# A change to a kernel

A Trainium2 kernel in raw Bass. Each change is traced through the code before it is run; then its result is given, and at the end why.

## The inputs

From the reference program:

~~~python
D_MODEL = 1024
BATCH = 1
SEQ = 256
DEPTH = 1
HEAD_DIM = 64
N_HEADS_MIX = D_MODEL // HEAD_DIM
N_FOX = N_HEADS_MIX // 2
N_MOBA = N_HEADS_MIX - N_FOX
FOX_W = N_FOX * HEAD_DIM
MOBA_W = N_MOBA * HEAD_DIM
IN_COLS = 3 * FOX_W + N_FOX + 3 * MOBA_W
FOX_Q_BLOCK = 128
MOBA_BLOCK = 256
MOBA_TOPK = 3
MOBA_Q_CHUNK = 16
N_BUCKETS = 32
MAX_DISTANCE = 128
N_MEM = 256
N_CROSS_HEADS = 4
CROSS_HEAD_DIM = D_MODEL // N_CROSS_HEADS
N_EXPERTS = 32
TOP_K = 4
D_EXPERT = D_MODEL
SWIGLU_LIMIT = 7.0
SWIGLU_ALPHA = 1.702
EXPERT_BLOCK = 128
DEEPNORM_ALPHA = (2 * DEPTH) ** 0.25
DEEPNORM_BETA = (8 * DEPTH) ** -0.25
LN_EPS = 1e-5
kernel_name = "fox_moba_hymba_deepnorm_moe"
_drawn_inputs = setup_inputs
def setup_inputs(seed: int = 0) -> dict:
    key = jax.random.key(seed)
    ks = jax.random.split(key, 24)
    D, L, F, E = D_MODEL, DEPTH, D_EXPERT, N_EXPERTS
    beta = DEEPNORM_BETA
    def nrm(k, shape, scale):
        return jax.random.normal(k, shape, jnp.float32) * scale
    col_scale = jnp.concatenate([
        jnp.ones((2 * FOX_W,), jnp.float32), jnp.full((FOX_W,), beta, jnp.float32),
        jnp.ones((N_FOX + 2 * MOBA_W,), jnp.float32), jnp.full((MOBA_W,), beta, jnp.float32)])
    return {
        "x": nrm(ks[0], (BATCH, SEQ, D), 1.0),
        "mem": nrm(ks[1], (BATCH, N_MEM, D), 1.0),
        "w_in": nrm(ks[2], (L, D, IN_COLS), D ** -0.5) * col_scale,
        "b_forget": 3.0 + nrm(ks[3], (L, N_FOX), 1.0),
        "w_mix_out": nrm(ks[4], (L, D, D), beta * D ** -0.5),
        "rel_bias": nrm(ks[5], (N_BUCKETS, N_MOBA), 0.5),
        "ln1_g": 1.0 + nrm(ks[6], (L, D), 0.02),
        "ln1_b": nrm(ks[7], (L, D), 0.02),
        "w_cq": nrm(ks[8], (L, D, D), D ** -0.5),
        "w_ck": nrm(ks[9], (L, D, D), D ** -0.5),
        "w_cv": nrm(ks[10], (L, D, D), beta * D ** -0.5),
        "w_co": nrm(ks[11], (L, D, D), beta * D ** -0.5),
        "ln2_g": 1.0 + nrm(ks[12], (L, D), 0.02),
        "ln2_b": nrm(ks[13], (L, D), 0.02),
        "w_router": nrm(ks[14], (L, D, E), D ** -0.5),
        "b_router": nrm(ks[15], (L, E), 0.01),
        "w_gate_up": nrm(ks[16], (L, E, D, 2 * F), beta * D ** -0.5),
        "b_gate_up": nrm(ks[17], (L, E, 2 * F), 0.01),
        "w_down": nrm(ks[18], (L, E, F, D), beta * F ** -0.5),
        "b_down": nrm(ks[19], (L, E, D), 0.01),
        "ln3_g": 1.0 + nrm(ks[20], (L, D), 0.02),
        "ln3_b": nrm(ks[21], (L, D), 0.02),
    }
def setup_inputs(seed=0):
    import zlib
    import numpy as np
    out = dict(_drawn_inputs(seed))
    spreads = {}
    factors = {'rel_bias': 2.713,
     'b_router': 20.811,
     'b_gate_up': 26.391,
     'b_down': 8.0,
     'ln3_g': 8.725,
     'ln3_b': 8.12}
    for name, (base, spread) in spreads.items():
        noise = np.random.default_rng([zlib.crc32(name.encode()), seed]).standard_normal(out[name].shape)
        drawn = base * np.exp(spread * noise) if base else spread * noise
        out[name] = __import__('jax').numpy.asarray(drawn.astype(out[name].dtype))
    for name, factor in factors.items():
        out[name] = (out[name] * factor).astype(out[name].dtype)
    return out
~~~

## The kernel

This version passes the check below. Parts that the changes do not touch are left out, as marked.

~~~python
import math
from contextlib import ExitStack
import numpy as np
import concourse.bass as bass
from concourse import mybir
P = 128
D = 1024
T = 256
TT = T // P
KD = D // P
HD = 64
NFOX = 8
# ... lines 13 to 19 left out
NE = 32
F = D
TOPK = 4
# ... lines 23 to 27 left out
HALF = 512
CAP = 64
# ... lines 30 to 32 left out
MAXX = (T * TOPK) // CAP
NSTEP = NE + MAXX + 2
C_ID = 0
C_AID = C_ID + P
C_TRI = C_AID + P
# ... lines 38 to 50 left out
BASE_PAIR = 6
GROUPS = ["qf", "kf", "vf", "qm", "km", "vm", "ck0", "ck1", "cv0", "wo0",
          "wo1", "cv1", "cq0", "cq1", "co0", "co1"]
GSLOTS = 6
# ... lines 55 to 61 stand in the diff
        return n
    big = exact + int(np.float32(math.log(n / exact)) / np.float32(math.log(MAXDIST / exact)) * (NBUCKETS - exact))
    return min(big, NBUCKETS - 1)
def constants():
# ... lines 66 to 68 left out
    c[:, C_AID:C_AID + P] = np.eye(P) * ALPHA
# ... lines 70 to 131 left out
def hybrid_layer(nc, x, mem, w_in, b_forget, w_mix_out, rel_bias, ln1_g, ln1_b, w_cq, w_ck, w_cv, w_co,
# ... lines 133 to 140 left out
    with ctx:
        ctx.enter_context(nc.allow_non_contiguous_dma("rows of weights, skewed and broadcast rows"))
        def sb(name, shape, dt=f32):
            return ctx.enter_context(nc.sbuf_tensor(name, shape, dt))
        def sem(name):
            return ctx.enter_context(nc.semaphore(name))
        ring = sb("ring", [P, NSLOT, SLOT])
# ... lines 148 to 159 stand in the diff
        PT = sb("PT", [P, 2, 512])
        NCt = sb("NCt", [P, 2, 3 * P])
        lncol = sb("lncol", [P, 4, KD])
        wf = sb("wf", [P, KD, NFOX])
# ... lines 164 to 171 left out
        mv = sb("mv", [P, 3, TT, 2])
        rstd = sb("rstd", [P, 3, TT, 2])
        wr = sb("wr", [P, KD, NE])
# ... lines 175 to 188 left out
        rsb = PT[:, 0, TT * TOPK * NE:HALF].rearrange("p (t c) -> p t c", t=TT)
        gbw = NCt[:, :, :].rearrange("p a b -> p (a b)")[:, 0:512].rearrange("p (s k e) -> p s k e", s=2, k=KD)
# ... lines 191 to 196 left out
        Pq = sb("Pq", [NQ, MAXX])
        ctl = sb("ctl", [1, MAXX + 1], i32)
        lng = [reg_a[:, 0:1024], x_nat[:, 0, :], x_nat[:, 0, :]]
        lnb = [reg_a[:, 1024:2048], x_nat[:, 1, :], x_nat[:, 1, :]]
        t5row = L[0:NMOBA, 0, 0:3 * P]
        after = L[:, :, :].rearrange("p a b -> p (a b)")
        flat_v = reg_v[:, :, :].rearrange("p t d -> p (t d)")
        rep = K[:, C_MASK:C_MASK + 384].rearrange("p (j t q) -> p j t q", j=2, t=TT)
# ... lines 205 to 209 left out
        fz = PT[0:NFOX, :, :].rearrange("p a b -> p (a b)").rearrange("p (i t) -> p i t", i=4)
        t5t = reg_a[:, :].rearrange("p (h s) -> p h s", h=NMOBA)
# ... lines 212 to 217 stand in the diff
        kT = reg_k[:, :].rearrange("p (i t) -> p i t", i=NH // 2)
        qcT = reg_q[:, 0:2048].rearrange("p (i t) -> p i t", i=KD)
        xgT = PT[:, :, :].rearrange("p a b -> p (a b)").rearrange("p (k c) -> p k c", k=KD)
# ... lines 221 to 224 left out
        ocT = reg_k[:, :].rearrange("p (k t) -> p k t", k=KD)
        oT = reg_q[:, 2048:4096].rearrange("p (k t) -> p k t", k=KD)
        ysb = flat_v[:, 512:1536].rearrange("p (i n) -> p i n", i=2)
        rT = after[:, 0:1024].rearrange("p (k t) -> p k t", k=KD)
# ... lines 229 to 234 stand in the diff
        gate_ps, up_ps, xy_ps, tr_ps = bank[0], bank[1], bank[2], bank[3]
        acc = [[bank[4], bank[5]], [bank[6], bank[7]]]
# ... lines 237 to 270 left out
        nmr_ready, xn_ready, gained2 = sem("nmr_ready"), sem("xn_ready"), sem("gained2")
        gained2_dve = sem("gained2_dve")
        x2_pool, x2_dve = sem("x2_pool"), sem("x2_dve")
# ... lines 274 to 283 left out
        gate_up_in = [sem(f"gate_up_in{c}") for c in range(2)]
        gate_up_half_in = [sem(f"gate_up_half_in{c}") for c in range(2)]
        down_in = [sem(f"down_in{c}") for c in range(2)]
        chunks_used = sem("chunks_used")
# ... lines 288 to 292 left out
        gu_done, gu_read = sem("gu_done"), sem("gu_read")
        g_ready, sig_ready, gs_ready, h_ready = sem("g_ready"), sem("sig_ready"), sem("gs_ready"), sem("h_ready")
        hT_done, hT_sb = sem("hT_done"), sem("hT_sb")
        y_done, y_sb = sem("y_done"), sem("y_sb")
        sgT_done, sgT_sb = sem("sgT_done"), sem("sgT_sb")
# ... lines 298 to 305 left out
        def wait_filled(eng, name):
            b, n = JOB[name]
            eng.wait_ge(filled[b], n + 1)
# ... lines 309 to 317 left out
        def group_tile(g):
            s = GROUPS.index(g) % GSLOTS
            return ring[:, s, :].rearrange("p (k n) -> p k n", n=HALF)
# ... lines 321 to 326 left out
        def group_source(g):
# ... lines 328 to 330 left out
            else:
                w = {"ck": w_ck, "cv": w_cv, "wo": w_mix_out, "cq": w_cq, "co": w_co}[g[:2]][0]
                w = w[:, int(g[2]) * HALF:(int(g[2]) + 1) * HALF]
            return w.rearrange("(k p) n -> p k n", p=P)
        def gate_up_source(e, c, rows=slice(0, GUJ)):
            w = w_gate_up[0][bass.ds(e, 1), c * GUJ * P:(c + 1) * GUJ * P, :]
            return w.rearrange("o (p j) n -> p (o j) n", p=P)[:, rows, :]
# ... lines 338 to 357 stand in the diff
            def load_small(g):
                if g == "qf":
                    sp.dma_start(K[:, 0:P], consts[:, 0:P]).then_inc(ident_in, 16)
# ... lines 361 to 364 left out
                elif g == "kf":
                    sp.dma_start(K[:, P:NCONST], consts[:, P:NCONST]).then_inc(const_in, 16)
                    sp.wait_ge(rel_one, 1)
                    sp.dma_start(rel1[0:NBUCKETS, :], rel_bias).then_inc(rel_in, 16)
                elif g == "vf":
                    sp.dma_start(mem_nat, mem[0].rearrange("(t p) d -> p t d", p=P)).then_inc(mem_in, 16)
                elif g == "vm":
# ... lines 372 to 375 left out
            for n, g in enumerate(GROUPS):
                load_small(g)
# ... lines 378 to 460 stand in the diff
                    sp.wait_ge(biased, TT * tt + half + 1)
                    sp.dma_start(out[0, tt * P:(tt + 1) * P, cols], y3[:, tt, cols]).then_inc(stored, 16)
            sp.wait_ge(stored, 16 * TT * 2)
        @block.gpsimd
        def _(pool):
# ... lines 466 to 469 left out
            def normalise(h, wid):
                pool.wait_ge(rsum_ready, h + 1)
                for tt, (a, b) in enumerate(wid):
                    last = nc.gpsimd.tensor_scalar(L[:, h % 4, a:b], L[:, h % 4, a:b],
                                                   rsums[:, h, tt:tt + 1], None, ALU.mult)
                last.then_inc(probs_ready, 1)
            def gain_and_bias(i, dst, tag):
                pool.wait_ge(ln_in[i], 32)
                for tt in range(TT):
                    wait_filled(pool, (tag, tt, 1))
                    nc.gpsimd.tensor_tensor(dst[:, tt, :], dst[:, tt, :], lng[i], ALU.mult).then_inc(gained, 1)
                    pool.wait_ge(gained, TT * i + tt + 1)
                    nc.gpsimd.tensor_tensor(dst[:, tt, :], dst[:, tt, :], lnb[i], ALU.add).then_inc(ln_out, 1)
            for h in range(NH):
                normalise(h, [(0, P), (P, 3 * P)])
            gain_and_bias(0, x1, "x1T")
            pool.wait_ge(lncol_in, 64)
            pool.wait_ge(router_in, 32)
            for i in range(2):
                last = nc.gpsimd.tensor_tensor(gbw[:, i, :, :], wr[:, :, :],
                                               lncol[:, 2 + i, :].rearrange("p (k e) -> p k e", e=1).to_broadcast([P, KD, NE]),
                                               ALU.mult)
            last.then_inc(gw_ready, 1)
            for h in range(NH, NH + NCH):
                normalise(h, [(0, 256), (256, 512)])
            pool.wait_ge(ln_in[1], 32)
# ... lines 496 to 504 stand in the diff
        def _(act):
            steps = [0]
# ... lines 507 to 510 left out
            def load_ln(i, g, b):
                act.dma_start(lng[i], g.to_broadcast([P, D])).then_inc(ln_in[i], 16)
                act.dma_start(lnb[i], b.to_broadcast([P, D])).then_inc(ln_in[i], 16)
            def copy(name, dst, src=None, scale=1.0):
                wait_filled(act, name)
                evac(nc.scalar.activation(dst, B(name)[:, :] if src is None else src, ACT.Copy, scale=scale), name)
# ... lines 517 to 521 left out
            chain(nc.scalar.activation(fz[:, 2, :], fz[:, 1, :], ACT.Exp, scale=-1.0))
# ... lines 523 to 532 left out
            act.dma_start(t5t, bass.AP(t5_dram.tensor, t5_dram.offset, [[1, P], [3 * P, NMOBA], [1, 2 * P]])).then_inc(t5_in, 16)
# ... lines 534 to 571 left out
            def std(i, tt):
                act.wait_ge(var_ready, TT * i + tt + 1)
                nc.scalar.activation(rstd[:, i, tt, 0:1], mv[:, i, tt, 1:2], ACT.Sqrt,
                                     bias=K[:, C_EPS:C_EPS + 1]).then_inc(std_ready, 1)
# ... lines 576 to 606 left out
            nc.scalar.activation(warm[:, 1:2], K[:, C_EPS:C_EPS + 1], ACT.Sqrt)
            for r in range(4):
                act.dma_start(bgu[r * NE:(r + 1) * NE, :], b_gate_up[0][:, r * HALF:(r + 1) * HALF]).then_inc(bgu_in, 16)
# ... lines 610 to 616 stand in the diff
            std(1, 0)
            for half in range(2):
# ... lines 619 to 622 left out
            nc.scalar.activation(warm[:, 2:3], K[:, C_EPS:C_EPS + 1], ACT.Exp)
# ... lines 624 to 627 left out
            nc.scalar.activation(warm[:, 3:4], K[:, C_EPS:C_EPS + 1], ACT.Sigmoid)
            def evac_xgT(half, m):
                act.wait_ge((xgTa_done, xgTb_done)[half], m)
                nc.scalar.activation(xgT[:, 4 * half:4 * half + 4, :],
                                     (xy_ps, tr_ps)[half][:, :].rearrange("p (k c) -> p k c", k=4),
# ... lines 633 to 635 left out
            def pair(p, last=False):
                for i in range(2):
                    act.wait_ge(g_ready, p * 2 + (i + 1))
                    nc.scalar.activation(sig, gbuf, ACT.Sigmoid, scale=SW_ALPHA).then_inc(sig_ready, 1)
                    if i == 0:
                        act.wait_ge(sgT_done, p + 1)
                        nc.scalar.activation(SgT[:, :, :], xy_ps[:, :].rearrange("p (i t) -> p i t", i=2),
                                             ACT.Copy).then_inc(sgT_sb, 1)
                    elif not last:
                        evac_xgT(1, p + 2)
                        evac_xgT(0, p + 2)
                    act.wait_ge(hT_done, p * 2 + (i + 1))
                    nc.scalar.activation(hT, tr_ps[:, :], ACT.Copy).then_inc(hT_sb, 1)
            pair(0)
            act.wait_ge(moe_zeroed, 1)
            act.dma_start(bdn[0:NE, :], b_down[0]).then_inc(bdn_in, 16)
            load_ln(2, ln3_g, ln3_b)
            with act.Fori(1, NE // 2 - 1) as p:
# ... lines 654 to 664 stand in the diff
            act.wait_ge(tile_done, 2)
            for half in range(2):
                last = nc.scalar.activation(y3[:, 1, half * HALF:(half + 1) * HALF], acc[1][half][:, :], ACT.Identity,
                                            accum_out=sums3[:, half:half + 1])
            chain(last)
            chain(nc.scalar.activation(sums3[:, 2:3], sums3[:, 0:1], ACT.Copy, scale=-1.0 / D))
            nc.scalar.activation(sums3[:, 3:4], sums3[:, 1:2], ACT.Identity, scale=-1.0 / D,
                                 bias=sums3[:, 2:3]).then_inc(mean_ready, 1)
            act.wait_ge(mean_ready, 1)
            for half in range(2):
                last = nc.scalar.activation(y3[:, 1, half * HALF:(half + 1) * HALF], acc[1][half][:, :], ACT.Square,
                                            bias=sums3[:, 3:4], accum_out=sums3[:, 4 + half:5 + half])
            chain(last)
            chain(nc.scalar.activation(mv[:, 2, 1, 0:1], sums3[:, 4:5], ACT.Identity, scale=1.0 / D,
                                       bias=K[:, C_EPS:C_EPS + 1]))
            nc.scalar.activation(rstd[:, 2, 1, 0:1], sums3[:, 5:6], ACT.Sqrt, scale=1.0 / D,
                                 bias=mv[:, 2, 1, 0:1]).then_inc(std_ready, 1)
        @block.vector
        def _(dve):
# ... lines 684 to 700 left out
            nc.vector.scalar_tensor_tensor(out=fz[:, 1, :], in0=fz[:, 0, :], scalar=-1.0, in1=fz[:, 0, :],
                                           op0=ALU.mult, op1=ALU.max).then_inc(fz_ready, 1)
# ... lines 703 to 769 left out
            def residual_half(i, src, dst, name, tt, half):
                wait_filled(dve, name)
                cols = slice(half * HALF, (half + 1) * HALF)
# ... lines 773 to 776 left out
            def variance(i, tt):
                nc.vector.bn_aggr(mv[:, i, tt, :], stats[:, i, tt, :, :].rearrange("p a b -> p (a b)")).then_inc(var_ready, 1)
# ... lines 779 to 782 left out
            def residual(i, src, dst, groups, tag):
                for tt in range(TT):
# ... lines 785 to 789 left out
                    for half in range(2):
                        cols = slice(half * HALF, (half + 1) * HALF)
                        nc.vector.tensor_scalar(dst[:, tt, cols], dst[:, tt, cols], mv[:, i, tt, 0:1], rstd[:, i, tt, 1:2],
                                                ALU.subtract, ALU.mult).then_inc(xhat_ready, 1)
# ... lines 794 to 828 left out
            def scaled(tt):
# ... lines 830 to 832 left out
                nc.vector.scalar_tensor_tensor(out=lgb[:, tt, :], in0=gcol[:, :], scalar=nmr[:, tt:tt + 1], in1=brow[:, :],
                                               op0=ALU.mult, op1=ALU.add).then_inc(nmr_ready, 1)
# ... lines 835 to 874 left out
            def places(dst, p, gates, tiles=range(TT)):
                for i in range(2):
                    for tt in tiles:
                        rk = RK[:, tt, bass.ds(p * 2 + i, 1)]
                        if gates:
                            last = nc.vector.tensor_scalar(
                                dst[:, tt, i * P:(i + 1) * P].rearrange("p (h c) -> p h c", h=2),
                                io64.rearrange("p (h c) -> p h c", h=1).to_broadcast([P, 2, CAP]), rk,
                                GT[:, tt, bass.ds(p * 2 + i, 1)], ALU.is_equal, ALU.mult)
# ... lines 884 to 886 left out
            def select(i, step):
                nc.vector.tensor_scalar(bsel[:, i, :], K[:, C_HM:C_HM + P], SEL[:, bass.ds(step, 1)], None,
                                        ALU.mult).then_inc(bsel_ready, 1)
# ... lines 890 to 893 left out
            chain(residual_half(1, x1, x1, ("co1", 1), 1, 1))
            variance(1, 1)
            rT_copy(1)
            scaled(1)
# ... lines 898 to 910 stand in the diff
            nc.vector.tensor_scalar(ntop[:, :], top[:, :, 0], -1.0, None, ALU.mult).then_inc(ntop_ready, 1)
            mask(1)
# ... lines 913 to 918 left out
            for tt in range(TT):
                last = nc.vector.scalar_tensor_tensor(out=E[:, tt, :], in0=E[:, tt, :], scalar=1.0, in1=M[:, tt, :],
                                                      op0=ALU.mult, op1=ALU.mult, accum_out=gsum[:, tt, 0:1])
            chain(last)
            chain(nc.vector.reciprocal(gsum[:, :, 1], gsum[:, :, 0]))
            for tt in range(TT):
                last = nc.vector.tensor_scalar(GT[:, tt, 0:NE], E[:, tt, :], gsum[:, tt, 1:2], None, ALU.mult)
            chain(last)
            def further_blocks():
                dve.wait_ge(tab_done, 1)
                nc.vector.tensor_copy(repT[:, :, :], xy_ps[0:NQ, :].rearrange("p (j t) -> p j t", j=2)).then_inc(tab_sb, 1)
                dve.wait_ge(tab_sb, 1)
                chain(nc.vector.tensor_reduce(out=cand[:, 0:1], in_=repT[:, 0, :], op=ALU.max, axis=AX))
                chain(nc.vector.tensor_scalar(repT[:, 0, :], repT[:, 0, :], K[0:NQ, C_BLK:C_BLK + 1], None, ALU.subtract))
                nc.vector.tensor_scalar(cand[:, 1:2], cand[:, 0:1], K[0:NQ, C_BLK:C_BLK + 1], None, ALU.is_gt).then_inc(cand_ready, 1)
                dve.wait_ge(cand_ready, 1)
                dve.wait_ge(pos_done, 1)
                chain(nc.vector.tensor_copy(cand[:, 2:3], xy_ps[0:NQ, 0:1]))
                nc.vector.tensor_scalar(Pq[:, :], K[0:NQ, C_IO32:C_IO32 + MAXX], cand[:, 2:3], cand[:, 1:2],
                                        ALU.is_equal, ALU.mult).then_inc(pq_ready, 1)
                dve.wait_ge(over_done, 1)
                ov = xy_ps
                for tt in range(TT):
                    nc.vector.tensor_copy(RK[:, tt, NE:NE + MAXX], ov[:, tt * MAXX:(tt + 1) * MAXX])
# ... lines 943 to 949 stand in the diff
            for b in range(XB):
                nc.vector.tensor_copy(rep[:, 0, :, b * NE:(b + 1) * NE], RK[:, :, 0:NE])
                last = nc.vector.tensor_copy(rep[:, 1, :, b * NE:(b + 1) * NE], GT[:, :, 0:NE])
            last.then_inc(rep_ready, 1)
            def pair(p, with_base=False):
                for i in range(2):
                    n1 = p * 2 + (i + 1)
                    dve.wait_ge(gu_done, n1)
                    nc.vector.tensor_scalar(gbuf, gate_ps[:, :], LIMIT, None, ALU.min).then_inc(g_ready, 1)
                    nc.vector.tensor_scalar(ubuf, up_ps[:, :], LIMIT, -LIMIT, ALU.min, ALU.max).then_inc(gu_read, 1)
                    select(i, p * 2 + (i + 2))
                    dve.wait_ge(sig_ready, n1)
                    dve.wait_ge(g_ready, n1)
# ... lines 963 to 969 stand in the diff
                    if i == 0:
                        places(S, p + 1, False).then_inc(s_ready, 1)
                    else:
                        places(Sg, p + 1, True).then_inc(sg_ready, 1)
                    dve.wait_ge(y_done, n1)
                    nc.vector.tensor_copy(ysb[:, i, :], xy_ps[:, :]).then_inc(y_sb, 1)
            with dve.Fori(0, BASE_PAIR) as p:
                pair(p)
# ... lines 978 to 986 stand in the diff
                last = nc.vector.bn_stats(stats[:, 2, 0, half, :], acc[0][half][:, :])
            chain(last)
            nc.vector.bn_aggr(mv[:, 2, 0, :], stats[:, 2, 0, :, :].rearrange("p a b -> p (a b)")).then_inc(var_ready, 1)
            dve.wait_ge(var_ready, TT * 2 + 1)
            dve.wait_ge(ln_in[2], 32)
            def gain(tt, half, mean, op):
                cols = slice(half * HALF, (half + 1) * HALF)
                nc.vector.scalar_tensor_tensor(out=y3[:, tt, cols], in0=acc[tt][half][:, :], scalar=mean,
                                               in1=lng[2][:, cols], op0=op, op1=ALU.mult).then_inc(gained3, 1)
            def scale_and_bias(tt, half):
                cols = slice(half * HALF, (half + 1) * HALF)
                dve.wait_ge(gained3, TT * tt + half + 1)
                nc.vector.scalar_tensor_tensor(out=y3[:, tt, cols], in0=y3[:, tt, cols], scalar=rstd[:, 2, tt, 1:2],
                                               in1=lnb[2][:, cols], op0=ALU.mult, op1=ALU.add).then_inc(biased, 1)
            for half in range(2):
                gain(0, half, mv[:, 2, 0, 0:1], ALU.subtract)
            dve.wait_ge(std_ready, TT * 2 + 1)
            chain(nc.vector.reciprocal(rstd[:, 2, 0, 1:2], rstd[:, 2, 0, 0:1]))
# ... lines 1005 to 1014 left out
        def _(pe):
            mm = nc.tensor.matmul
# ... lines 1017 to 1222 left out
            def router_part(tt, half):
# ... lines 1224 to 1227 left out
                for j in range(4):
                    k = 4 * half + j
                    last = mm(B(name)[j * NE:(j + 1) * NE, 0:P], gbw[:, 0, k, :], rT[:, k, :],
# ... lines 1231 to 1233 left out
            def router(tt):
# ... lines 1235 to 1237 left out
                fill(mm(B(name)[:, 0:NE], rsb[:, tt, :], K[:, C_STK:C_STK + NE], start=True, stop=True), name)
            def rank(tt):
                name = ("rank", tt)
                wait_bank(pe, name)
                if tt == 1:
                    mm(B(name)[:, 0:NE], one, M[:, 0, :], start=True, stop=False)
                pe.wait_ge(mask_ready, tt + 1)
                fill(mm(B(name)[:, 0:NE], tri, M[:, tt, :], start=(tt == 0), stop=True), name)
            def gather(half, tiles=range(TT)):
# ... lines 1247 to 1254 stand in the diff
            tokens_out("co0", 0, ocT, cross_arrived)
            tokens_out("co1", 0, ocT)
# ... lines 1257 to 1259 left out
            tokens_out("co1", 1, ocT, between={
# ... lines 1261 to 1268 left out
            pe.wait_ge(x2_pool, 2)
# ... lines 1270 to 1273 left out
            def base(p):
                pe.wait_ge(rep_ready, 1)
                pe.wait_ge(y_sb, p * 2)
                for j in range(2):
                    for tt in range(TT):
                        last = nc.tensor.transpose(xy_ps[0:NQ, j * T + tt * P:j * T + (tt + 1) * P], rep[:, j, tt, :], ident)
# ... lines 1280 to 1286 stand in the diff
                pe.wait_ge(bdn_in, 16)
                pe.wait_ge(tab_sb, 1)
                for tt in range(TT):
                    for half in range(2):
                        mm(acc[tt][half][:, :], repT[:, 1, tt * P:(tt + 1) * P], bdn[0:NQ, half * HALF:(half + 1) * HALF],
                           start=False, stop=False, skip_group_check=True)
                pe.wait_ge(pq_ready, 1)
                for j in range(2):
                    for tt in range(TT):
                        c = (2 * j + tt) * MAXX
                        mm(xy_ps[:, c:c + MAXX], repT[:, j, tt * P:(tt + 1) * P], Pq[:, :], start=True, stop=True)
                mm(xy_ps[:, 4 * MAXX:5 * MAXX], K[0:NQ, C_SEL:C_SEL + P], Pq[:, :], start=True, stop=True)
                mm(xy_ps[0:1, 5 * MAXX:6 * MAXX], K[0:NQ, C_EID:C_EID + 1], Pq[:, :], start=True, stop=True)
                mm(xy_ps[0:1, 6 * MAXX:6 * MAXX + 1], K[0:NQ, C_ONE:C_ONE + 1], cand[:, 1:2],
                   start=True, stop=True).then_inc(over_done, 1)
            def scatter(i, opens=False):
                for tt in range(TT):
                    for half in range(2):
                        rows = slice(half * CAP, (half + 1) * CAP)
                        last = mm(acc[tt][half][:, :], SgT[rows, i, tt * P:(tt + 1) * P], ysb[rows, i, :],
# ... lines 1307 to 1311 left out
            def biases(n, i):
                if not (type(n) is int and n == 0):
                    pe.wait_ge(gu_read, n)
                pe.wait_ge(bsel_ready, n + 1)
# ... lines 1316 to 1322 stand in the diff
                for k in range(KD):
# ... lines 1324 to 1334 stand in the diff
                            last = mm(ps[half * CAP:(half + 1) * CAP, :], xgT[:, k, i * CAP:(i + 1) * CAP],
                                      w[:, col:col + HALF], start=False, stop=(k == KD - 1), skip_group_check=True)
                    if j % 2 == 1 and k < KD - 1:
                        last.then_inc(chunks_used, 1)
                last.then_inc(gu_done, 1)
# ... lines 1340 to 1353 stand in the diff
                                  w[:, j, half * HALF:(half + 1) * HALF], start=(k == 0), stop=(k == KD - 1))
                    if j == DNJ - 1 and k < KD - 1:
# ... lines 1356 to 1363 stand in the diff
                if with_base:
                    base(p)
                    pe.wait_ge(tables_ready, 1)
                pe.wait_ge(sg_ready, p + 1)
                for i in range(2):
                    for tt in range(TT):
                        done = nc.tensor.transpose(xy_ps[:, i * T + tt * P:i * T + (tt + 1) * P],
                                                   Sg[:, tt, i * P:(i + 1) * P], ident)
                done.then_inc(sgT_done, 1)
                pe.wait_ge(xgTb_sb, p + 1)
                transpose_h(p * 2 + 1)
# ... lines 1375 to 1382 stand in the diff
                pe.wait_ge(y_sb, p * 2 + 1)
                scattered(0, first)
                if not last:
                    gather(0)
                    pe.wait_ge(xgTb_sb, p + 2)
                transpose_h(p * 2 + 2)
                if not last:
# ... lines 1390 to 1396 stand in the diff
            biases(0, 0)
            rank(1)
            pe.wait_ge(s_ready, 1)
            pe.wait_ge(x2_dve, 1)
            gather(0, (1,))
            pe.wait_ge(x2_dve, 2)
# ... lines 1403 to 1427 stand in the diff
       "ln2_g", "ln2_b", "w_router", "b_router", "w_gate_up", "b_gate_up", "w_down", "b_down", "ln3_g", "ln3_b"]
def kernel(**inputs):
# ... lines 1430 to 1435 left out
    out = nc.dram_tensor("out", (1, T, D), mybir.dt.float32, kind="ExternalOutput").ap()
# ... lines 1437 to 1439 left out
~~~

## The check

Each version is built for the chip and then run in the instruction-level simulator with its race detector on. The run must end, and the outputs must be finite and agree with the reference within bounds. A version can fail by a data race, a semaphore race, a deadlock, NaN or inf, wrong values, a read of memory that it has not written, or a refusal by the build. The simulator fills memory that was never written with NaN and refuses most reads of bytes that still belong to an earlier tile.

## Change 1, to the kernel above

~~~diff
--- before.py
+++ after.py
@@ -55,7 +55,9 @@
 GUJ = 4
 DNJ = 4
 SLOT = 4096
-NSLOT = 7
+NSLOT = 8
+PERIOD = 4
+LEAD = 12
 def t5_bucket(n):
     exact = NBUCKETS // 2
     if n < exact:
@@ -148,12 +150,12 @@
         K = sb("K", [P, NCONST])
         x_nat = sb("x_nat", [P, TT, D])
         reg_a = sb("reg_a", [P, 2048])
-        reg_bc = sb("reg_bc", [P, 2, KD, T])
+        reg_bc = ring[:, 7, :].rearrange("p (r k t) -> p r k t", r=2, k=KD)
         reg_b, reg_c = reg_bc[:, 0, :, :], reg_bc[:, 1, :, :]
-        reg_q = sb("reg_q", [P, 4096])
+        reg_q = ring[:, 6, :]
         reg_k = sb("reg_k", [P, 2048])
         reg_v = sb("reg_v", [P, TT, D])
-        reg_kv = ring[:, NSLOT - 1, :]
+        reg_kv = sb("reg_kv", [P, 4096])
         kcT = reg_kv[:, 0:2048].rearrange("p (k m) -> p k m", k=KD)
         vc = reg_kv[:, 2048:4096].rearrange("p (t d) -> p t d", t=2)
         L = sb("L", [P, 4, 512])
@@ -212,6 +214,10 @@
         t5rev = t5t[:, :, ::-1]
         mem_nat = reg_a[:, :].rearrange("p (t d) -> p t d", t=2)
         x2 = mem_nat
+        def by_rows(flat):
+            return flat.rearrange("p (q j) -> p q j", j=GUJ)
+        def x2_half(tt, half):
+            return x2[:, tt, half * HALF:(half + 1) * HALF].rearrange("p (j q) -> p q j", j=GUJ)
         y3 = mem_nat
         qT = reg_q[:, 0:2048].rearrange("p (i t) -> p i t", i=NPAIR)
         probsT = [PT[:, 0, 0:3 * P], PT[:, 1, 0:3 * P], NCt[:, 0, :], NCt[:, 1, :]]
@@ -229,6 +235,7 @@
         gbuf = reg_k[:, 1024:1536]
         ubuf = reg_k[:, 1536:2048]
         sig = reg_v[:, 0, 0:512]
+        hbuf = reg_kv[:, 0:512]
         x1 = reg_v
         ident = K[:, C_ID:C_ID + P]
         bank = [ctx.enter_context(nc.psum_tensor(f"bank{b}", [P, HALF], f32)) for b in range(8)]
@@ -338,20 +345,18 @@
         def down_source(e, c):
             w = w_down[0][bass.ds(e, 1), c * DNJ * P:(c + 1) * DNJ * P, :]
             return w.rearrange("o (p j) n -> p (o j) n", p=P)
-        early_q, early_bc = reg_q[:, :], reg_bc[:, :, :, :].rearrange("p a k t -> p (a k t)")
-        FIRST = [[ring[:, 0, :], ring[:, 1, :]], [ring[:, 2, :], ring[:, 3, :]]]
-        SECOND = [[early_q, early_bc], [ring[:, 6, :], ring[:, 0, :]]]
-        STEADY = [[ring[:, 3, :], ring[:, 4, :]], [ring[:, 5, :], ring[:, 6, :]]]
         HALVES = (slice(0, 2), slice(2, 4))
-        def two_rows(slot):
-            return slot.rearrange("p (j n) -> p j n", j=2)
+        def slot_of(e, chunk):
+            return (6 * e + chunk) % NSLOT
+        def two_rows(e, c, half):
+            return ring[:, slot_of(e, 2 * c + half), :].rearrange("p (j n) -> p j n", j=2)
         def gate_up_row(k, e):
-            slot = {0: FIRST, 1: SECOND}.get(e, STEADY)[k // GUJ][k % GUJ // 2]
-            return two_rows(slot)[:, k % 2, :]
-        def gate_up_slots(c):
-            return ring[:, 3 + 2 * c:5 + 2 * c, :].rearrange("p a (j n) -> p (a j) n", j=2)
-        def down_slot(c, e):
-            return ring[:, {0: 4, 1: 1}.get(e, 0) + c, :].rearrange("p (j n) -> p j n", j=DNJ)
+            return two_rows(e, k // GUJ, k % GUJ // 2)[:, k % 2, :]
+        def gate_up_slots(e, c):
+            at = slot_of(e, 2 * c)
+            return ring[:, at:at + 2, :].rearrange("p a (j n) -> p (a j) n", j=2)
+        def down_slot(e, c):
+            return ring[:, slot_of(e, 4 + c), :].rearrange("p (j n) -> p j n", j=DNJ)
         block = ctx.enter_context(nc.Block())
         @block.sync
         def _(sp):
@@ -378,83 +383,85 @@
                 if n >= GSLOTS:
                     wait_filled(sp, (GROUPS[n - GSLOTS], 1))
                 sp.dma_start(group_tile(g), group_source(g)).then_inc(group_in[n % GSLOTS], 16)
-            def load_half(e, slot, c, half):
+            def load_half(e, c, half):
                 done = (gate_up_half_in, gate_up_in)[half][c]
-                sp.dma_start(two_rows(slot), gate_up_source(e, c, HALVES[half])).then_inc(done, 16)
-            def load_gate_up(e, c):
-                sp.dma_start(gate_up_slots(c), gate_up_source(e, c)).then_inc(gate_up_in[c], 16)
-            def load_down(e, c, slot=None):
-                sp.dma_start(down_slot(c, slot), down_source(e, c)).then_inc(down_in[c], 16)
+                sp.dma_start(two_rows(e, c, half), gate_up_source(e, c, HALVES[half])).then_inc(done, 16)
+            def load_gate_up(e, c, r):
+                sp.dma_start(gate_up_slots(r, c), gate_up_source(e, c)).then_inc(gate_up_in[c], 16)
+            def load_down(e, c, r):
+                sp.dma_start(down_slot(r, c), down_source(e, c)).then_inc(down_in[c], 16)
             wait_filled(sp, ("wo1", 1))
             load_down(0, 0, 0)
             wait_filled(sp, ("cq0", 1))
-            load_half(0, FIRST[0][0], 0, 0)
+            load_half(0, 0, 0)
             wait_filled(sp, ("cq1", 1))
-            load_half(0, FIRST[0][1], 0, 1)
+            load_half(0, 0, 1)
             wait_filled(sp, ("cv1", 1))
             load_down(0, 1, 0)
             wait_filled(sp, ("cqk", NCH - 1))
-            sp.wait_ge(gate_up_half_in[0], 16)
-            load_half(1, SECOND[0][0], 0, 0)
             sp.wait_ge(gate_up_in[0], 16)
-            load_half(1, SECOND[0][1], 0, 1)
+            load_gate_up(1, 0, 1)
             wait_filled(sp, ("co0", 1))
-            load_half(0, FIRST[1][0], 1, 0)
+            load_half(0, 1, 0)
+            wait_filled(sp, ("co1", 1))
+            load_half(0, 1, 1)
+            sp.wait_ge(chunks_used, 1)
             sp.wait_ge(gate_up_half_in[1], 16)
-            load_half(1, SECOND[1][0], 1, 0)
-            wait_filled(sp, ("co1", 1))
-            load_half(0, FIRST[1][1], 1, 1)
-            sp.wait_ge(chunks_used, 1)
+            load_half(1, 1, 0)
+            sp.wait_ge(chunks_used, 2)
             sp.wait_ge(gate_up_in[1], 16)
-            load_half(1, SECOND[1][1], 1, 1)
-            sp.wait_ge(chunks_used, 2)
+            load_half(1, 1, 1)
+            sp.wait_ge(chunks_used, 3)
             sp.wait_ge(down_in[0], 16)
             load_down(1, 0, 1)
-            sp.wait_ge(chunks_used, 3)
+            sp.wait_ge(gu_done, 1)
             sp.wait_ge(down_in[1], 16)
             load_down(1, 1, 1)
-            sp.wait_ge(chunks_used, 4)
-            sp.wait_ge(gate_up_in[0], 32)
-            load_gate_up(2, 0)
-            sp.wait_ge(y_done, 1)
-            sp.wait_ge(chunks_used, 4 + 3)
-            sp.wait_ge(gate_up_in[1], 32)
-            load_gate_up(2, 1)
-            sp.wait_ge(gu_done, 2)
-            sp.wait_ge(down_in[0], 32)
-            load_down(2, 0)
-            sp.wait_ge(chunks_used, 4 + 4)
-            sp.wait_ge(down_in[1], 32)
-            load_down(2, 1)
-            def load_expert(e, n):
+            def load_expert(e, n, r, halves=False):
+                sp.wait_ge(gate_up_in[0], n * 16)
+                if halves:
+                    sp.wait_ge(chunks_used, n * 4 - 4)
+                    load_half(e, 0, 0)
+                sp.wait_ge(y_done, n - 1)
+                if halves:
+                    load_half(e, 0, 1)
+                    sp.wait_ge(chunks_used, n * 4 - 3)
+                    load_half(e, 1, 0)
+                else:
+                    load_gate_up(e, 0, r)
                 sp.wait_ge(chunks_used, n * 4 - 2)
-                load_gate_up(e, 0)
+                if halves:
+                    load_half(e, 1, 1)
+                else:
+                    load_gate_up(e, 1, r)
+                sp.wait_ge(down_in[0], n * 16)
+                sp.wait_ge(chunks_used, n * 4 - 1)
+                load_down(e, 0, r)
+                sp.wait_ge(down_in[1], n * 16)
                 sp.wait_ge(gu_done, n)
-                load_gate_up(e, 1)
+                load_down(e, 1, r)
+            def load_later(e, n, r):
+                sp.wait_ge(chunks_used, n * 4 - 2)
+                load_gate_up(e, 0, r)
+                load_gate_up(e, 1, r)
                 sp.wait_ge(chunks_used, n * 4)
-                load_down(e, 0)
+                load_down(e, 0, r)
                 sp.wait_ge(y_done, n)
-                load_down(e, 1)
-            with sp.Fori(3, NE - 1) as n:
-                load_expert(n, n)
-            e = NE - 1
-            for c in range(2):
-                for half in range(2):
-                    if (c, half) == (1, 1):
-                        sp.wait_ge(gu_done, e)
-                    else:
-                        sp.wait_ge(chunks_used, e * 4 - 3 + 2 * c + half)
-                    load_half(e, STEADY[c][half], c, half)
-            sp.wait_ge(chunks_used, e * 4)
-            load_down(e, 0)
-            sp.wait_ge(y_done, e)
-            load_down(e, 1)
+                load_down(e, 1, r)
+            for e in range(2, LEAD):
+                load_expert(e, e, e % PERIOD)
+            with sp.Fori(LEAD // PERIOD, NE // PERIOD - 1) as q:
+                for r in range(PERIOD):
+                    load_later(q * PERIOD + r, q * PERIOD + r, r)
+            for e in range(NE - PERIOD, NE):
+                load_expert(e, e, e % PERIOD, halves=e == NE - 1)
             sp.wait_ge(tables_ready, 1)
-            pairs = sp.value_load(ctl[0:1, MAXX:MAXX + 1], min_val=0, max_val=MAXX // 2)
-            with sp.If(pairs > 0):
-                with sp.Fori(0, pairs * 2) as m:
-                    e = sp.value_load(ctl[0:1, bass.ds(m, 1)], min_val=0, max_val=NE - 1)
-                    load_expert(e, m + NE)
+            rounds = sp.value_load(ctl[0:1, MAXX:MAXX + 1], min_val=0, max_val=MAXX // PERIOD)
+            with sp.If(rounds > 0):
+                with sp.Fori(0, rounds) as q:
+                    for r in range(PERIOD):
+                        e = sp.value_load(ctl[0:1, bass.ds(q * PERIOD + r, 1)], min_val=0, max_val=NE - 1)
+                        load_later(e, q * PERIOD + (r + NE), r)
             for tt in range(TT):
                 for half in range(2):
                     cols = slice(half * HALF, (half + 1) * HALF)
@@ -496,9 +503,11 @@
             for n, (tt, half) in enumerate(((0, 0), (0, 1))):
                 cols = slice(half * HALF, (half + 1) * HALF)
                 pool.wait_ge(xn_ready, n + 1)
-                nc.gpsimd.tensor_tensor(x2[:, tt, cols], x2[:, tt, cols], lng[1][:, cols], ALU.mult).then_inc(gained2, 1)
+                nc.gpsimd.tensor_tensor(x2_half(tt, half), x2_half(tt, half), by_rows(lng[1][:, cols]),
+                                        ALU.mult).then_inc(gained2, 1)
                 pool.wait_ge(gained2, n + 1)
-                nc.gpsimd.tensor_tensor(x2[:, tt, cols], x2[:, tt, cols], lnb[1][:, cols], ALU.add).then_inc(x2_pool, 1)
+                nc.gpsimd.tensor_tensor(x2_half(tt, half), x2_half(tt, half), by_rows(lnb[1][:, cols]),
+                                        ALU.add).then_inc(x2_pool, 1)
             pool.wait_ge(gu_done, 1)
             nc.gpsimd.memset(bdn, 0.0).then_inc(moe_zeroed, 1)
         @block.scalar
@@ -610,7 +619,7 @@
             def normalise(tt, half):
                 cols = slice(half * HALF, (half + 1) * HALF)
                 act.wait_ge(nmr_ready, tt + 1)
-                nc.scalar.activation(x2[:, tt, cols], x1[:, tt, cols], ACT.Identity, scale=rstd[:, 1, tt, 1:2],
+                nc.scalar.activation(x2_half(tt, half), by_rows(x1[:, tt, cols]), ACT.Identity, scale=rstd[:, 1, tt, 1:2],
                                      bias=nmr[:, tt:tt + 1]).then_inc(xn_ready, 1)
             def four(name):
                 return B(name)[:, :].rearrange("p (k t) -> p k t", k=4)
@@ -654,11 +663,11 @@
                 pair(p)
             pair(NE // 2 - 1, last=True)
             act.wait_ge(tables_ready, 1)
-            extra = act.value_load(ctl[0:1, MAXX:MAXX + 1], min_val=0, max_val=MAXX // 2)
-            with act.If(extra > 0):
+            rounds = act.value_load(ctl[0:1, MAXX:MAXX + 1], min_val=0, max_val=MAXX // PERIOD)
+            with act.If(rounds > 0):
                 evac_xgT(1, NE // 2 + 1)
                 evac_xgT(0, NE // 2 + 1)
-                with act.Fori(NE // 2, extra + NE // 2) as p:
+                with act.Fori(NE // 2, rounds * 2 + NE // 2) as p:
                     pair(p)
             nc.scalar.activation(warm[:, 4:5], K[:, C_EPS:C_EPS + 1], ACT.Sqrt)
             std(2, 0)
@@ -898,13 +907,13 @@
             rpart_copy(1)
             def gain2(half):
                 cols = slice(half * HALF, (half + 1) * HALF)
-                nc.vector.scalar_tensor_tensor(out=x2[:, 1, cols], in0=x1[:, 1, cols], scalar=mv[:, 1, 1, 0:1],
-                                               in1=lng[1][:, cols], op0=ALU.subtract, op1=ALU.mult).then_inc(gained2_dve, 1)
+                nc.vector.scalar_tensor_tensor(out=x2_half(1, half), in0=by_rows(x1[:, 1, cols]), scalar=mv[:, 1, 1, 0:1],
+                                               in1=by_rows(lng[1][:, cols]), op0=ALU.subtract, op1=ALU.mult).then_inc(gained2_dve, 1)
             def scale_and_bias2(half):
                 cols = slice(half * HALF, (half + 1) * HALF)
                 dve.wait_ge(gained2_dve, half + 1)
-                nc.vector.scalar_tensor_tensor(out=x2[:, 1, cols], in0=x2[:, 1, cols], scalar=rstd[:, 1, 1, 1:2],
-                                               in1=lnb[1][:, cols], op0=ALU.mult, op1=ALU.add).then_inc(x2_dve, 1)
+                nc.vector.scalar_tensor_tensor(out=x2_half(1, half), in0=x2_half(1, half), scalar=rstd[:, 1, 1, 1:2],
+                                               in1=by_rows(lnb[1][:, cols]), op0=ALU.mult, op1=ALU.add).then_inc(x2_dve, 1)
             dve.wait_ge(ln_in[1], 32)
             gain2(0)
             logits(1)
@@ -943,7 +952,7 @@
                     nc.vector.tensor_copy(GT[:, tt, NE:NE + MAXX], ov[:, (2 + tt) * MAXX:(3 + tt) * MAXX])
                 nc.vector.tensor_copy(SEL[:, NE:NE + MAXX], ov[:, 4 * MAXX:5 * MAXX])
                 nc.vector.tensor_copy(ctl[:, 0:MAXX], ov[0:1, 5 * MAXX:6 * MAXX])
-                nc.vector.tensor_scalar(ctl[:, MAXX:MAXX + 1], ov[0:1, 6 * MAXX:6 * MAXX + 1], 0.5, 0.25,
+                nc.vector.tensor_scalar(ctl[:, MAXX:MAXX + 1], ov[0:1, 6 * MAXX:6 * MAXX + 1], 0.25, 0.375,
                                         ALU.mult, ALU.add).then_inc(tables_ready, 1)
                 dve.wait_ge(tables_ready, 1)
             places(Sg, 0, True).then_inc(sg_ready, 1)
@@ -963,7 +972,8 @@
                     nc.vector.tensor_tensor(gbuf, gbuf, sig, ALU.mult).then_inc(gs_ready, 1)
                     dve.wait_ge(gs_ready, n1)
                     dve.wait_ge(gu_read, n1)
-                    nc.vector.scalar_tensor_tensor(out=ubuf, in0=ubuf, scalar=1.0, in1=gbuf,
+                    nc.vector.scalar_tensor_tensor(out=hbuf.rearrange("p (j q) -> p q j", j=DNJ), in0=by_rows(ubuf), scalar=1.0,
+                                                   in1=by_rows(gbuf),
                                                    op0=ALU.add, op1=ALU.mult).then_inc(h_ready, 1)
                     if with_base and i == 0:
                         further_blocks()
@@ -978,9 +988,9 @@
             pair(BASE_PAIR, with_base=True)
             with dve.Fori(BASE_PAIR + 1, NE // 2) as p:
                 pair(p)
-            extra = dve.value_load(ctl[0:1, MAXX:MAXX + 1], min_val=0, max_val=MAXX // 2)
-            with dve.If(extra > 0):
-                with dve.Fori(NE // 2, extra + NE // 2) as p:
+            rounds = dve.value_load(ctl[0:1, MAXX:MAXX + 1], min_val=0, max_val=MAXX // PERIOD)
+            with dve.If(rounds > 0):
+                with dve.Fori(NE // 2, rounds * 2 + NE // 2) as p:
                     pair(p)
             dve.wait_ge(tile_done, 1)
             for half in range(2):
@@ -1247,8 +1257,7 @@
                 for tt in tiles:
                     for j in range(4):
                         k = 4 * half + j
-                        d = (k // GUJ) * GUJ * P + k % GUJ
-                        last = mm((xy_ps, tr_ps)[half][:, j * P:(j + 1) * P], x2[:, tt, d:d + GUJ * (P - 1) + 1:GUJ],
+                        last = mm((xy_ps, tr_ps)[half][:, j * P:(j + 1) * P], x2[:, tt, k * P:(k + 1) * P],
                                   S[:, tt, :], start=(tt == 0 and j == 0), stop=(tt == TT - 1), skip_group_check=True)
                 if TT - 1 in tiles:
                     last.then_inc((xgTa_done, xgTb_done)[half], 1)
@@ -1280,7 +1289,7 @@
                 last.then_inc(tab_done, 1)
                 for tt in range(TT):
                     for half in range(2):
-                        mm(acc[tt][half][:, :], K[:, C_AID:C_AID + P], x2[:, tt, half * HALF:(half + 1) * HALF],
+                        mm(acc[tt][half][:, :], K[:, C_AID:C_AID + P], x2_half(tt, half),
                            start=False, stop=False, skip_group_check=True)
                 pe.wait_ge(cand_ready, 1)
                 mm(xy_ps[0:NQ, 0:1], K[0:NQ, C_STR:C_STR + NQ], cand[:, 1:2], start=True, stop=True).then_inc(pos_done, 1)
@@ -1316,7 +1325,7 @@
                 for g, ps in enumerate((gate_ps, up_ps)):
                     rows = slice(g * 2 * NE, (g + 1) * 2 * NE)
                     mm(ps[:, :], bsel[rows, i, :], bgu[rows, :], start=True, stop=False, skip_group_check=True)
-            def gate_up(p, i, first, halves=0):
+            def gate_up(p, i, r, halves=(0, 0)):
                 n = p * 2 + i
                 if i == 0:
                     pe.wait_ge(xgTa_sb, p + 1)
@@ -1324,11 +1333,11 @@
                     if i == 0 and k == KD // 2:
                         pe.wait_ge(xgTb_sb, p + 1)
                     c, j = k // GUJ, k % GUJ
-                    if halves and j == 0:
-                        pe.wait_ge(gate_up_half_in[c], halves * 16)
-                    elif j == (2 if halves else 0):
+                    if halves[c] and j == 0:
+                        pe.wait_ge(gate_up_half_in[c], halves[c] * 16)
+                    elif j == (2 if halves[c] else 0):
                         pe.wait_ge(gate_up_in[c], n * 16 + 16)
-                    w = gate_up_row(k, i if first else None)
+                    w = gate_up_row(k, r)
                     for ps, c0 in ((gate_ps, 0), (up_ps, F)):
                         for half in range(2):
                             col = c0 + half * HALF
@@ -1340,14 +1349,14 @@
             def transpose_h(n1):
                 pe.wait_ge(h_ready, n1)
                 for j in range(4):
-                    last = nc.tensor.transpose(tr_ps[:, j * P:(j + 1) * P], ubuf[:, j:j + DNJ * (P - 1) + 1:DNJ], ident)
+                    last = nc.tensor.transpose(tr_ps[:, j * P:(j + 1) * P], hbuf[:, j * P:(j + 1) * P], ident)
                 last.then_inc(hT_done, 1)
-            def down(p, i, ks, first):
-                for k in ks:
+            def down(p, i, r):
+                for k in range(KD):
                     c, j = k // DNJ, k % DNJ
                     if j == 0:
                         pe.wait_ge(down_in[c], (p * 2 + i) * 16 + 16)
-                    w = down_slot(c, i if first else None)
+                    w = down_slot(r, c)
                     a = (k % 4) * P + (k // 4) * CAP
                     for half in range(2):
                         last = mm(xy_ps[half * CAP:(half + 1) * CAP, :], hT[:, a:a + CAP],
@@ -1356,8 +1365,8 @@
                         last.then_inc(chunks_used, 1)
                 if k == KD - 1:
                     last.then_inc(y_done, 1)
-            def pair(p, first=False, with_base=False, last=False):
-                gate_up(p, 0, first, 1 if first else 0)
+            def pair(p, r, first=False, with_base=False, last=False):
+                gate_up(p, 0, r, (1, 1) if first else (0, 0))
                 if not first:
                     pe.wait_ge(y_sb, p * 2)
                     scattered(1)
@@ -1375,8 +1384,8 @@
                 biases(p * 2 + 1, 1)
                 pe.wait_ge(sgT_sb, p + 1)
                 pe.wait_ge(hT_sb, p * 2 + 1)
-                down(p, 0, range(KD), first)
-                gate_up(p, 1, first, 2 if first else 3 if last else 0)
+                down(p, 0, r)
+                gate_up(p, 1, r + 1, (0, 2) if first else (2, 3) if last else (0, 0))
                 if not last:
                     pe.wait_ge(s_ready, p + 2)
                     gather(1)
@@ -1390,7 +1399,7 @@
                     biases(p * 2 + 2, 0)
                     pe.wait_ge(xgTa_sb, p + 2)
                 pe.wait_ge(hT_sb, p * 2 + 2)
-                down(p, 1, range(KD), first)
+                down(p, 1, r + 1)
             wait_evacuated(pe, ("rT", 0, 1))
             wait_evacuated(pe, ("rpart", 0))
             pe.wait_ge(bgu_in, 64)
@@ -1403,25 +1412,31 @@
             gather(1, (1,))
             for b in range(8):
                 pe.wait_ge(evacuated[b], USES[b])
-            pair(0, first=True)
-            with pe.Fori(1, BASE_PAIR) as p:
-                pair(p)
-            pair(BASE_PAIR, with_base=True)
-            with pe.Fori(BASE_PAIR + 1, NE // 2 - 1) as p:
-                pair(p)
-            pair(NE // 2 - 1, last=True)
+            pair(0, 0, first=True)
+            pair(1, 2)
+            with pe.Fori(1, BASE_PAIR // 2) as q:
+                pair(q * 2, 0)
+                pair(q * 2 + 1, 2)
+            pair(BASE_PAIR, 0, with_base=True)
+            pair(BASE_PAIR + 1, 2)
+            with pe.Fori(BASE_PAIR // 2 + 1, NE // PERIOD - 1) as q:
+                pair(q * 2, 0)
+                pair(q * 2 + 1, 2)
+            pair(NE // 2 - 2, 0)
+            pair(NE // 2 - 1, 2, last=True)
             pe.wait_ge(tables_ready, 1)
-            extra = pe.value_load(ctl[0:1, MAXX:MAXX + 1], min_val=0, max_val=MAXX // 2)
-            with pe.If(extra > 0):
+            rounds = pe.value_load(ctl[0:1, MAXX:MAXX + 1], min_val=0, max_val=MAXX // PERIOD)
+            with pe.If(rounds > 0):
                 pe.wait_ge(s_ready, NE // 2 + 1)
                 gather(1)
                 pe.wait_ge(y_sb, NE)
                 gather(0)
                 biases(NE, 0)
-                with pe.Fori(NE // 2, extra + NE // 2) as p:
-                    pair(p)
-            pe.wait_ge(y_sb, extra * 2 + NE)
-            pe.wait_ge(sgT_sb, extra + NE // 2)
+                with pe.Fori(NE // PERIOD, rounds + NE // PERIOD) as q:
+                    pair(q * 2, 0)
+                    pair(q * 2 + 1, 2)
+            pe.wait_ge(y_sb, rounds * 4 + NE)
+            pe.wait_ge(sgT_sb, rounds * 2 + NE // 2)
             for done in scatter(1):
                 done.then_inc(tile_done, 1)
 INS = ["x", "mem", "w_in", "b_forget", "w_mix_out", "rel_bias", "ln1_g", "ln1_b", "w_cq", "w_ck", "w_cv", "w_co",
~~~

### Trace

1. The hunks in order.
- Constants: `NSLOT` becomes 8, with `PERIOD = 4` and `LEAD = 12`.
- Buffers: `reg_bc` and `reg_q` move into ring slots 7 and 6, and `reg_kv` becomes its own tensor.
- Views: `by_rows` and `x2_half` are added, and `hbuf` is `reg_kv[:, 0:512]`.
- Slot helpers: `slot_of(e, chunk) = (6 * e + chunk) % NSLOT`.
- sp: new start-up loads, `load_expert`, `load_later`, and loops in periods of four. These use `gate_up_in`, `gate_up_half_in`, `down_in`, `chunks_used`, `gu_done` and `y_done`.
- pool, act and dve: x2 is written permuted. `ctl`'s last word now counts rounds. h goes to `hbuf`.
- pe: contiguous gather and transpose reads, a strided base operand, a row argument `r`, tuple `halves`, and two pairs per loop trip.

2. Space. The ring gains 16 KiB per partition and `reg_kv` gains 4096·4 = 16 KiB. `reg_bc` returns 2·8·256·4 = 16 KiB and `reg_q` returns 16 KiB. The net is zero, so space closes.

3. Slots. Expert 0 has gate-up 0,1,2,3 and down 4,5. Expert 1 has 6,7,0,1 and 2,3. Expert 2 has 4,5,6,7 and 0,1. Expert 3 has 2,3,4,5 and 6,7. Since 6·4 = 24 is 0 mod 8, expert 4 repeats expert 0. The first slot of each gate-up chunk is even, so `ring[:, at:at + 2, :]` never crosses slot 7.

4. Start-up overwrites. Slots 6 and 7 hold `reg_q` and `reg_bc`. Their first load, `load_gate_up(1, 0, 1)`, follows `wait_filled(sp, ("cqk", NCH - 1))`. The old code loaded `early_q` and `early_bc`, the same two regions, after that same wait. The remaining readers stand in lines left out. Groups use slots 0 to 5 only: cq0, cq1, co0 and co1 are indices 12 to 15, giving slots 0 to 3, and wo1 and cv1 give 4 and 5. Each expert 0 load follows the matching `wait_filled`.

5. Increments per expert on pe. `chunks_used` rises at k = 1, 3, 5 of gate-up and at k = 3 of down, which is four. `gu_done` covers k = 7 of gate-up and `y_done` covers k = 7 of down. Expert 1's slot 0 waits for 1, slot 1 for 2, slot 2 for 3 and slot 3 for `gu_done` 1. All four have their last reads behind them.

6. Ring bytes in `load_expert(2, 2, 2)`. Slots 4,5 are expert 0's down, free at `y_done` 1. Slots 6,7 are expert 1's first chunk, free at `chunks_used` 6, which is `n * 4 - 2`. Slot 0 waits for 7 and slot 1 for `gu_done` 2. The last static trip, e = 31, uses slot 2 after 120 (expert 29's first down chunk), slot 3 after `y_done` 30, slots 4 and 5 after 121 and 122, slot 6 after 123, and slot 7 after `gu_done` 31. For `load_later` with n = 12, `chunks_used` 46 also implies that expert 10's down is finished, since pe issues it earlier. The bytes are safe.

7. Semaphores of the same loads: is each earlier DMA on a semaphore known to have landed before the next one goes out?
- `gate_up_in[0]`: `load_expert` waits `n * 16`. In `load_later`, pe's k = 3 implies that pe passed its own wait for it.
- `down_in[0]` and `down_in[1]`: `load_expert` waits both at `n * 16`. In `load_later`, `chunks_used` n·4 and `y_done` n imply them.
- `gate_up_in[1]`: `load_expert` never waits for it. The removed `sp.wait_ge(gate_up_in[1], 32)` and the old `sp.wait_ge(gu_done, n)` before the second chunk have no successor.

8. Does another wait imply it? By hand for n = 2: sp issued `load_half(1, 1, 1)`, which takes `gate_up_in[1]` from 16 to 32. It then passes `chunks_used` 3, `down_in[0]` 16, `gu_done` 1, `down_in[1]` 16, `gate_up_in[0]` 32, `y_done` 1 and `chunks_used` 6. Value 6 is expert 1's matmuls at k = 3. For expert 1, pe waits `gate_up_in[1] >= 32` only at k = 6, with `halves[1] = 2` and j = 2. So expert 1's second half may still be arriving when `load_gate_up(2, 1, 2)` is issued on the same semaphore. `down_in` 16 and `y_done` 1 concern expert 0, and nothing orders the two DMAs.

9. A middle trip, `load_later` with n = 16. After `chunks_used` 62, which is expert 15 at k = 3, sp issues `load_gate_up(e, 1, r)` on `gate_up_in[1]`, while pe waits for 256 only at expert 15's k = 4. The same gap recurs. At e = 31, `load_half(e, 1, 1)` after 122 has it again.

10. Does the shared sp queue close it? The Trainium skill's DMA page states that completion is not FIFO per issuing engine, that up to 16 engines each post their own part of the count, and that two DMAs in flight on one semaphore can let a wait pass before the first has landed. The expert 2 load can therefore supply part of the 32 that pe's expert 1 wait needs. This is a wait that different increments can meet. It stays open.

11. The x2 permutation. `x2_half` stores logical column 512·half + 4q + j at 512·half + 128j + q. The old gather read `d = (k // GUJ) * GUJ * P + k % GUJ` with step 4, and the new `x2[:, tt, k * P:(k + 1) * P]` reads those same values. Base's `x2_half` restores logical order with 128·4 = 512 elements. All writers shown use the same view.

12. `hbuf`. The dve writes j·128 + q, and transposes read block j, matching the old stride 4. It overlays `kcT`, and h comes only after `gu_done`. Reuse for h n+1 follows the next `gu_done`, which pe issues after the transposes of h n. It closes.

13. Rounds. 0.25·n + 0.375 gives 0.375, 0.625, 1.375, 1.625 for n = 0, 1, 4, 5, and nearest rounding gives 0, 1, 1, 2. The former 0.5·n + 0.25 relied on the same rounding. With `MAXX` 16 the maximum is 4 rounds, hence 8 pairs, the former bound. act and dve run rounds·2 pairs, and pe runs two pairs per round.

14. pe pairs. Trips are p = 0, 1; q = 1, 2 gives 2 to 5; then 6, 7; q = 4 to 6 gives 8 to 13; then 14, 15. Rows 0 and 2 alternate. `gate_up_half_in[0]` reaches 32 and `gate_up_half_in[1]` reaches 48, matching `(2, 3)`.

15. Weighing. Bytes, layout, counts and space hold. The open fault is `gate_up_in[1]`, first met at expert 2 and present on every later trip that lacks a landing wait. The forecast is a semaphore race. The doubt is whether the detector orders same-queue DMA increments.

Verdict before the run: it fails with a semaphore race (chance of passing: 21 in 100).

### Result

The version failed with a semaphore race.

~~~text
SemaphoreRace: SP (I-124) increments semaphore 175:gate_up_in1 from 32 to 48 and is not ordered after PE (I-2822)'s wait for it >= 32, which can be met by SP (I-113) (incremented it to 32) and also by this update: on hardware the wait may pass after either.
~~~

## Trying a fix

Steps 7 to 10 found it: semaphore 175 is `gate_up_in[1]`; I-113 matches `load_half(1, 1, 1)`, I-124 `load_gate_up(2, 1, 2)`, and I-2822 expert 1's wait for 32. A landing wait at `n * 16` is needed in both loaders, covering step 9's later trips and expert 31.

~~~diff
--- before.py
+++ after.py
@@ -431,4 +431,5 @@
                     load_gate_up(e, 0, r)
                 sp.wait_ge(chunks_used, n * 4 - 2)
+                sp.wait_ge(gate_up_in[1], n * 16)
                 if halves:
                     load_half(e, 1, 1)
@@ -444,4 +445,5 @@
                 sp.wait_ge(chunks_used, n * 4 - 2)
                 load_gate_up(e, 0, r)
+                sp.wait_ge(gate_up_in[1], n * 16)
                 load_gate_up(e, 1, r)
                 sp.wait_ge(chunks_used, n * 4)
~~~

Each expert raises `gate_up_in[1]` once by 16, so `n * 16` is exactly what stands before expert n's load, expert 31 and the rounds included. The new increment then follows the ones that pe's wait counts. The wait concerns only loads already issued, so it adds no deadlock. Space is unchanged. The remaining risk is a second fault behind this one, in the left-out readers of slots 6 and 7 or in the rounds. Chance of passing: 85 in 100.

The patched version passed the check.

The run bears out that the two waits together order the loads on `gate_up_in[1]`; the patched version was not run on a chip. The patch cures the fault, since sp now issues the second chunk only after the previous expert's has landed. It gives up the overlap of those two transfers; the early release at `n * 4 - 2` stays. The two hunks ran together, so neither is proven alone. No further printed load shows the gap. A landing wait is one way and not the only one: `sp.wait_ge(gu_done, n)` before the second chunk would also order that load after pe's wait.

## Why change 1 failed

The rule behind the message: an increment that a wait did not count is safe when it is ordered after that wait or after the increments that the wait counted. Before the change, `sp.wait_ge(gu_done, n)` ahead of `load_gate_up(e, 1)` gave the first order, and expert 2's own landing wait gave the second. On a chip, the Trainium skill's DMA page supports the harm: pe could read stale weights (not run).

The trace in hindsight. The forecast before the run was right, and step 8 decided it. Step 15's doubt about same-queue increments is settled for the checker: it does not accept sp's issue order as ordering the increments.

The message does not name step 9's later trips and expert 31. The code shows the same gap there, and the patched version covers them with the same count, `n * 16`. Step 4 rested on left-out readers of the two regions, as it says. Step 13's nearest rounding is taken over from the former formula, not derived.

To carry over. When a change to a load schedule drops or moves waits, check for each DMA semaphore that the next load on it is ordered after the consumer's wait for the previous value, or after the increments which that wait counts, for instance by the issuer's own wait for that value; a free slot and a shared queue do not by themselves give that order.
